# A change to a kernel

A Trainium2 kernel in raw Bass. Each change is traced through the code before it is run; then its result is given, and at the end why.

## The inputs

From the reference program:

~~~python
D_MODEL = 1024
BATCH = 1
SEQ = 256
DEPTH = 1
N_HEADS_DIL = 6
N_HEADS_MOBA = 6
N_HEADS_MEM = 4
N_HEADS_MIX = N_HEADS_DIL + N_HEADS_MOBA + N_HEADS_MEM
HEAD_DIM = D_MODEL // N_HEADS_MIX
W_DIL = N_HEADS_DIL * HEAD_DIM
W_MOBA = N_HEADS_MOBA * HEAD_DIM
W_MEM = N_HEADS_MEM * HEAD_DIM
MIX_WIDTH = W_DIL + W_MOBA + W_MEM
IN_WIDTH = 3 * W_DIL + 3 * W_MOBA + W_MEM
DIL_CONFIGS = ((128, 1), (512, 4), (2048, 16))
BAND_BLOCK = 128
MOBA_BLOCK = 256
MOBA_TOPK = 3
MOBA_QBLOCK = 128
MEM_LEN = 256
PEER_HEADS = 8
PEER_NKEYS = 128
PEER_EXPERTS = PEER_NKEYS * PEER_NKEYS
PEER_TOPK = 16
PEER_DKEY = 256
PEER_CHUNK = 128
RMS_EPS = 1e-6
NEG_INF = -1e30
DEPTH_2 = 2
CHUNK = 64
Q_BLOCK = 128
EPS = 1e-6
HEAD_DIM_2 = 64
FOX_HEADS = 8
FOX_W = FOX_HEADS * HEAD_DIM_2
SB_HEADS = 8
SB_W = SB_HEADS * HEAD_DIM_2
MLA_HEADS = 8
MLA_Q_RANK = 384
MLA_KV_RANK = 256
MLA_NOPE = 64
MLA_ROPE = 32
MLA_V = 64
MLA_W = MLA_HEADS * MLA_V
ROPE_BASE = 10000.0
N_BRANCH = 3
def setup_inputs(seed=0):
    out = dict(first_inputs(seed))
    for name, value in second_inputs(seed + 1).items():
        if name != "x":
            out[name + "_2"] = value
    return out
def setup_inputs(seed=0):
    import zlib
    import numpy as np
    out = dict(_drawn_inputs(seed))
    spreads = {}
    factors = {'qg_dil': 4.753,
     'kg_dil': 4.646,
     'qg_moba': 3.911,
     'kg_moba': 4.167,
     'qg_mem': 4.331,
     'kg_mem': 3.908,
     'g_memtok': 3.229,
     'og_dil': 3.725,
     'og_moba': 3.534,
     'og_mem': 4.26,
     'g_ffn': 2.944,
     'g_mix_2': 2.832,
     'b_ada_2': 5.403,
     'g_mla_q_2': 8.0,
     'w_mla_uq_2': 2.874,
     'g_mla_kv_2': 8.0}
    for name, (base, spread) in spreads.items():
        noise = np.random.default_rng([zlib.crc32(name.encode()), seed]).standard_normal(out[name].shape)
        drawn = base * np.exp(spread * noise) if base else spread * noise
        out[name] = jnp.asarray(drawn.astype(out[name].dtype))
    for name, factor in factors.items():
        out[name] = (out[name] * factor).astype(out[name].dtype)
    return out
~~~

## The kernel

This version passes the check below. Parts that the changes do not touch are left out, as marked.

~~~python
import math
from contextlib import ExitStack
import numpy as np
import concourse.bass as bass
from concourse import mybir
F32 = mybir.dt.float32
F32R = mybir.dt.float32r
U32 = mybir.dt.uint32
I32 = mybir.dt.int32
ALU = mybir.AluOpType
ACT = mybir.ActivationFunctionType
AX_X = mybir.AxisListType.X
P = 128
D = 1024
DC = D // P
S = 256
HD = 64
EPS = 1e-6
NEG = -1e30
SCALE = 1.0 / math.sqrt(HD)
MLA_SCALE = 96 ** -0.5
NLAYER = 2
FT = 22
NKEY = 128
LOWEST = -3.0e38
RING = 6
W_IN_QK, W_IN_V, MEM_K, MEM_V, W_OUT1, PEER_Q = 14, 8, 2, 2, 8, 16
ADA = 48
PEER_SLOTS = 2 * NKEY
S_QK = 0
S_V = S_QK + W_IN_QK
S_MEM = S_V + W_IN_V
S_OUT1 = S_MEM + MEM_K + MEM_V
S_PQ = S_OUT1 + W_OUT1
S_PEER = S_PQ + PEER_Q
S_LAYER = S_PEER + PEER_SLOTS
PEER_HALVES, FFN_HALVES = 2 * PEER_SLOTS, 6 * FT
L_F, L_FQK, L_FV, L_KR, L_QL, L_KVL, L_SQK, L_SV, L_UQ, L_UK, L_UV, L_GATE, L_WO, L_OUT, L_FFN, L_SLOTS = (
    int(x) for x in np.cumsum([0, 1, 8, 4, 2, 3, 2, 8, 4, 4, 2, 2, 24, 12, 8, 3 * FT]))
NSLOT = S_LAYER + NLAYER * L_SLOTS
assert S_LAYER % RING == 0 and L_SLOTS % RING == 0
T_QK, T_V, T_MEM, T_PQ, T_KEYS, T_TURN, T_LAYER = (
    int(x) for x in np.cumsum([0, W_IN_QK, 4, 4, PEER_Q, 8, 3]))
LT_F, LT_FQK, LT_FV, LT_KR, LT_QL, LT_KVL, LT_SQK, LT_SV, LT_UQ, LT_UK, LT_UV, LT_GATE, L_TILES = (
    int(x) for x in np.cumsum([0, 1, 8, 2, 2, 3, 2, 8, 2, 8, 4, 2, 24]))
assert L_TILES % 2 == 0
N_X, N_MEM, N_GROUP, N_PEER, N_LAYER, L_NORMS = 0, 1, 2, 5, 6, 4
LN_MIX, LN_CQ, LN_CKV, LN_FFN = range(4)
HEADS1, HEADS2, SBH = 16, 16, 8
M_OUT1, L_MIX = 8, 32
C_ONES, C_BONES, C_IDENT, C_TRI, C_CAUS, C_CHNK, C_SB01, C_SBNEG, C_IOTA, C_IOTA16, C_INV, C_KEEP = (
    int(x) for x in np.cumsum([0, 128, 128, 128, 128, 384, 384, 384, 384, 128, 16, 2]))
E_DIST, E_LOGM, E_COLS = 0, 384, 768
# ... lines 54 to 61 left out
    def rows(f):
        q = np.arange(S)[:, None]
        k = np.arange(S)[None, :]
        m = np.broadcast_to(f(q, k), (S, S))
        return np.concatenate([m[:P, :P], m[P:, :]], axis=1).astype(np.float32)
    def cols(f):
        k = np.arange(S)[:, None]
        q = np.arange(S)[None, :]
        m = np.broadcast_to(f(q, k), (S, S))
        return np.concatenate([m[:P, :], m[P:, P:]], axis=1).astype(np.float32)
# ... lines 72 to 82 left out
    def seen(q, k):
        d = q - k
        n = ((d >= 0) & (d <= 128)).astype(int) + ((d >= 0) & (d % 4 == 0)) + ((d >= 0) & (d % 16 == 0))
        return np.where(n > 0, np.log(np.maximum(n, 1)), NEG)
    early[:, E_LOGM:E_LOGM + 384] = rows(seen)
    return keep, early
def head_rows():
    sel = np.zeros((8, 8 * P), np.float32)
    for h in range(8):
        sel[h, h * P:(h + 1) * P] = 1
    return sel
SLOPES = [2.0 ** (-8.0 * n / 12) for n in range(1, 13)]
DIL_SLOPES, MOBA_SLOPES = SLOPES[0::2], SLOPES[1::2]
V_GMIX, V_GMEM, V_GQK, V_OG, V_GFFN, V_C, V_GFIN, V_B2, V_LAYER = (
    int(x) for x in np.cumsum([0, 8, 8, 16, 8, 8, 8, 8, 2]))
VL_GMIX, VL_GFFN, VL_GQ, VL_GKV, VL_BADA, VL_BF, VL_COLS = (
    int(x) for x in np.cumsum([0, 8, 8, 3, 2, 48, 1]))
VN = V_B2 + 0
VN = V_LAYER + NLAYER * VL_COLS
def build(nc, stream, consts, early, vecs, x_in, mem_in, keys_in, pos_in, cond_in, sel_in, ada_in, out):
    with ExitStack() as ctx:
        def sb(name, shape, dt=F32):
            return ctx.enter_context(nc.sbuf_tensor(name, shape, dt))
        def sem(name):
            return ctx.enter_context(nc.semaphore(name))
# ... lines 108 to 110 left out
        uT = sb("uT", [P, DC, S])
# ... lines 112 to 120 left out
        u_hi = nc.alloc_sbuf_tensor_at("u_hi", [P, DC, S], F32R, offset=sq_at)
        u_lo = nc.alloc_sbuf_tensor_at("u_lo", [P, DC, S], F32R, offset=uT_at)
# ... lines 123 to 133 left out
            def __init__(self):
                self.at = 0
            def __call__(self, *shape):
                n = int(np.prod(shape))
                v = arena[:, self.at:self.at + n]
                self.at += n
                assert self.at <= NKEY * S
                if len(shape) == 2:
                    v = v.rearrange("p (a b) -> p a b", a=shape[0])
                if len(shape) == 3:
                    v = v.rearrange("p (a b c) -> p a b c", a=shape[0], b=shape[1])
                return v
# ... lines 146 to 178 left out
        G = arena[:, :].rearrange("p (i t) -> p i t", i=NKEY)
# ... lines 180 to 201 left out
        gates = cut(24, S)
# ... lines 203 to 212 left out
        bank = [ctx.enter_context(nc.psum_tensor(f"bank{i}", [P, 512], F32)) for i in range(8)]
        ONES = cst[:, C_ONES:C_ONES + P]
        BONES = cst[:, C_BONES:C_BONES + P]
        IDENT = cst[:, C_IDENT:C_IDENT + P]
        TRI = cst[:, C_TRI:C_TRI + P]
# ... lines 218 to 231 left out
        tile_full = sem("tile_full")
# ... lines 233 to 255 left out
        usplit_ready = sem("normed_parts_ready")
# ... lines 257 to 292 left out
        def layer_col(n):
            return V_LAYER + n
        @block.sync
        def _(sp):
# ... lines 297 to 306 left out
            with sp.Fori(1, 1 + nfirst) as it:
                for s in range(RING):
                    sp.wait_ge(slot_begun, it * RING + (s + 2 - RING))
                    sp.dma_start(ring[:, s, :], stream[it * RING + s]).then_inc(loaded[s], 16)
            sp.wait_ge(mix_taken, M_OUT1)
            sp.dma_start(keysT, keys_in).then_inc(keys_loaded, 16)
            with sp.Fori(1 + nfirst, NSLOT // RING) as it:
                for s in range(RING):
                    sp.wait_ge(slot_begun, it * RING + (s + 2 - RING))
                    sp.dma_start(ring[:, s, :], stream[it * RING + s]).then_inc(loaded[s], 16)
            sp.wait_ge(fin_ready, 1)
            sp.dma_start(out, uT[:, :, :]).then_inc(stored, 16)
            sp.wait_ge(stored, 16)
        @block.tensor
        def _(pe):
            def slot(n, uses=0):
                pe.wait_ge(loaded[n % RING], (uses + (n // RING + 1)) * 16)
                return ring[:, n % RING, :]
            def free_bank(t, more=0):
                if not isinstance(more, int) or t >= 2:
                    pe.wait_ge(tile_out, more + (t - 1))
                return bank[t % 2]
            def linear(n, t, src, kc, uses=0, more=0, width=P):
                w = slot(n, uses)
                b = free_bank(t, more)
                for c in range(kc):
                    m = pe.matmul(b[0:width, 0:S], w[:, c * width:(c + 1) * width], src[:, c, :],
                                  start=c == 0, stop=c == kc - 1)
                    if c == 0:
                        m.then_inc(slot_begun, 1)
                m.then_inc(tile_full, 1)
                return m
            def tokens_major(n, t, src, kc, per, width, uses=0, more=0):
                for c in range(kc):
                    if c % per == 0:
                        w = slot(n + c // per, uses)
                    if c == 0:
                        pe.wait_ge(tile_out, more + t) if (t or not isinstance(more, int)) else None
                    for tt in range(2):
                        m = pe.matmul(bank[(t + tt) % 2][:, 0:width], src[:, c, tt * P:(tt + 1) * P],
                                      w[:, (c % per) * width:(c % per + 1) * width],
                                      start=c == 0, stop=c == kc - 1)
                        if c % per == 0 and tt == 0:
                            m.then_inc(slot_begun, 1)
                m.then_inc(tile_full, 2)
            def square_sum(k, chunks, more=0):
                pe.wait_ge(sq_ready, more + (k + 1))
                for c in range(chunks):
                    m = pe.matmul(bank[2][:, 0:S], ONES, sq[:, c, :], start=c == 0, stop=c == chunks - 1)
                m.then_inc(sum_ready, 1)
            def attention(heads, n0, pair0, kind, more=0, pmore=0):
                def c(m, v):
                    return m + v
                def scores(a):
                    pe.wait_ge(score_read, more + max(n0, n0 + a - 1)) if (a >= 2 or not isinstance(more, int)) else None
                    b = bank[2 + a % 2]
                    parts = kind(a)
                    for qt, lo, hi, col in ([(0, 0, 256, 0), (1, 0, 256, 256)] if heads[a][0]
                                            else [(0, 0, 128, 0), (1, 0, 256, 128)]):
                        for i, (lhs, rhs) in enumerate(parts):
                            m = pe.matmul(b[:, col:col + hi - lo], lhs(qt), rhs[:, lo:hi],
                                          start=i == 0, stop=i == len(parts) - 1)
                    m.then_inc(score_full, 1)
                def turn(a):
                    pe.wait_ge(prob_ready, more + n0 + a + 1)
                    if a >= 2 or not isinstance(more, int):
                        pe.wait_ge(pt_copied, more + max(n0, n0 + a - 1))
                    b, pr = bank[4 + a % 2], pr_sb[:, a % 3, :]
                    moves = ([(0, 0), (256, 128), (128, 256), (384, 384)] if heads[a][0]
                             else [(0, 0), (128, 128), (256, 256)])
                    for s, d in moves:
                        m = pe.transpose(b[:, d:d + P], pr[:, s:s + P], IDENT)
                    m.then_inc(pt_full, 1)
                def values(a):
                    full, v, h = heads[a]
                    pe.wait_ge(pt_copied, more + n0 + a + 1)
                    if a % 2 == 0 and (a >= 4 or not isinstance(pmore, int)):
                        pe.wait_ge(out_taken, pmore + max(pair0, pair0 + a // 2 - 1))
                    o = bank[6 + (a // 2) % 2][(a % 2) * HD:(a % 2 + 1) * HD, 0:S]
                    pt = pt_sb[:, a % 2, :]
                    pe.matmul(o, v[:, 0, h * HD:(h + 1) * HD], pt[:, 0:256], start=True, stop=False)
                    if full:
                        m = pe.matmul(o, v[:, 1, h * HD:(h + 1) * HD], pt[:, 256:512], start=False, stop=True)
                    else:
                        m = pe.matmul(o[:, P:S], v[:, 1, h * HD:(h + 1) * HD], pt[:, 256:384],
                                      start=False, stop=True)
                    m.then_inc(pv_full, 1)
                for a in range(len(heads) + 3):
                    if a < len(heads):
                        scores(a)
                    if 0 <= a - 2 < len(heads):
                        turn(a - 2)
                    if 0 <= a - 3:
                        values(a - 3)
# ... lines 401 to 419 left out
            def kind1(a):
                qt, kt, _, _, _, h = heads1[a]
                p0 = (h % 2) * HD
                return [(lambda q: qk[p0:p0 + HD, qt, q * P:(q + 1) * P], qk[p0:p0 + HD, kt, :])]
# ... lines 424 to 426 left out
            pe.wait_ge(og_ready, 1)
            def mix(n, j, src, kc, c0=0, uses=0, more=0, base=0):
                w = slot(n, uses)
                if j >= 2 or not isinstance(more, int):
                    pe.wait_ge(mix_taken, more + (j - 1))
                for c in range(kc):
                    m = pe.matmul(bank[4 + j % 2][:, 0:S], w[:, (c0 + c) * P:(c0 + c + 1) * P], src[:, c, :],
                                  start=c == 0, stop=c == kc - 1)
                    if c == 0 and c0 == 0:
                        m.then_inc(slot_begun, 1)
                m.then_inc(mix_full, 1)
# ... lines 438 to 445 left out
            for j in range(8):
                tt, g0 = j // 4, (j % 4) * 4
                b = free_bank(T_KEYS + j)
                for g in range(4):
                    side, h = (g0 + g) // 8, (g0 + g) % 8
                    m = pe.matmul(b[:, g * P:(g + 1) * P], qry[:, 2 * h + side, tt * P:(tt + 1) * P],
                                  keysT[:, g0 + g, :], start=True, stop=True)
                m.then_inc(tile_full, 1)
            pe.wait_ge(picks_ready, 1)
            for k in range(3):
                b = free_bank(T_TURN + k)
                for tt in range(2):
                    m = pe.transpose(b[:, tt * P:(tt + 1) * P], picks[:, k, tt, :], IDENT)
                m.then_inc(tile_full, 1)
            pe.wait_ge(tile_out, T_LAYER)
            pe.drain().then_inc(pg_full, 2)
            with pe.Fori(0, S // 8) as it:
# ... lines 463 to 469 left out
            def zero_sums():
                pe.wait_ge(acc_zero, 1)
                for b in range(4):
                    pe.matmul(bank[4 + b][:, :], act2[:, 0, 0:P], cst[:, C_IDENT:C_IDENT + 512],
                              start=True, stop=False, skip_group_check=True)
            def passes(h, before, outs, u, l, **flags):
                pe.wait_ge(lo_ready, before + (h + 1))
                for c in range(4):
                    cc = (h % 2) * 4 + c
                    hi = part_hi[:, h % 4, c * P:(c + 1) * P]
                    lo = part_lo[:, h % 4, c * P:(c + 1) * P]
                    o, first, last = outs(cc)
                    m = pe.matmul(o, hi, u(cc), start=first, stop=False, **flags)
                    if c == 0 and h % 2 == 0:
                        m.then_inc(slot_begun, 1)
                    m = pe.matmul(o, hi, l(cc), start=False, stop=False, **flags)
                    if c == 0:
                        m.then_inc(half_begun, 1)
                    m = pe.matmul(o, lo, u(cc), start=False, stop=last, **flags)
                return m
            def expert_act(i, k, turns):
                more = turns * 6
                if not isinstance(more, int) or i >= 2:
                    pe.wait_ge(gelu_done, more + i)
                for h in (2 * k, 2 * k + 1):
                    m = passes(h, turns * 24, lambda c: (bank[i % 2][:, 0:S], c == 0, c == DC - 1),
                               lambda c: u_hi[:, c, :], lambda c: u_lo[:, c, :])
                m.then_inc(a_full, 1)
            def expert_sum(i, k, turns):
                pe.wait_ge(w_ready, turns * 6 + (i + 1))
                for h in (2 * k, 2 * k + 1):
                    m = passes(h, turns * 24, lambda c: (bank[4 + c // 2][:, (c % 2) * S:(c % 2 + 1) * S], False, False),
                               lambda c: w_hi[:, i % 2, :], lambda c: w_lo[:, i % 2, :], skip_group_check=True)
                m.then_inc(y_step, 1)
            zero_sums()
            pe.wait_ge(pg_out, S // 4 + 2)
            pe.wait_ge(usplit_ready, 1)
            expert_act(0, 0, 0)
            with pe.Fori(0, (NKEY - 2) // 6) as it:
                for r in range(1, 7):
                    expert_act(r, 2 * r - 1, it)
# ... lines 511 to 515 left out
            with pe.Fori(0, NLAYER) as l:
                uses, tiles = l * (L_SLOTS // RING), l * L_TILES
                def lin(n, t, src, kc, width=P):
                    linear(S_LAYER + n, T_LAYER + t, src, kc, uses, tiles, width)
                square_sum(N_LAYER + LN_MIX, DC, l * L_NORMS)
                pe.wait_ge(u_ready, l * 2 + 4)
                lin(L_F, LT_F, uT, DC, 8)
                for j in range(8):
                    lin(L_FQK + j, LT_FQK + j, uT, DC)
                tokens_major(S_LAYER + L_FV, T_LAYER + LT_FV, uT, DC, 2, 512, uses, tiles)
                for n0, t0, k in ((L_KR, LT_KR, 2), (L_QL, LT_QL, 3), (L_KVL, LT_KVL, 2), (L_SQK, LT_SQK, 8)):
                    for j in range(k):
                        lin(n0 + j, t0 + j, uT, DC)
                tokens_major(S_LAYER + L_SV, T_LAYER + LT_SV, uT, DC, 2, 512, uses, tiles)
                square_sum(N_LAYER + LN_CQ, 3, l * L_NORMS)
                square_sum(N_LAYER + LN_CKV, 2, l * L_NORMS)
                pe.wait_ge(cq_ready, l + 1)
                for j in range(8):
                    w = slot(S_LAYER + L_UQ + j // 2, uses)
                    b = free_bank(T_LAYER + LT_UQ + j, tiles)
                    for c in range(3):
                        m = pe.matmul(b[:, 0:S], w[:, ((j % 2) * 3 + c) * P:((j % 2) * 3 + c + 1) * P], qlT[:, c, :],
                                      start=c == 0, stop=c == 2)
                        if c == 0 and j % 2 == 0:
                            m.then_inc(slot_begun, 1)
                    m.then_inc(tile_full, 1)
                for j in range(4):
                    w = slot(S_LAYER + L_UK + j // 2, uses)
                    b = free_bank(T_LAYER + LT_UK + j, tiles)
                    for c in range(2):
                        m = pe.matmul(b[:, 0:S], w[:, ((j % 2) * 2 + c) * P:((j % 2) * 2 + c + 1) * P], kvlT[:, c, :],
                                      start=c == 0, stop=c == 1)
                        if c == 0 and j % 2 == 0:
                            m.then_inc(slot_begun, 1)
                    m.then_inc(tile_full, 1)
                tokens_major(S_LAYER + L_UV, T_LAYER + LT_UV, kvlT, 2, 1, 512, uses, tiles)
                with pe.Fori(0, 24 // RING) as it:
                    for s in range(RING):
                        linear(S_LAYER + L_GATE + s, T_LAYER + LT_GATE + s, uT, DC, uses + it, tiles + it * RING)
                pe.wait_ge(cum_ready, l + 1)
                pe.wait_ge(sel_loaded, 16)
                pe.wait_ge(rot_ready, l + 1)
                def kind2(a):
                    h = a % 8
                    p0, r0 = (h % 2) * HD, (h % 4) * 32
                    if a < 8:
                        return [(lambda q: fqk[p0:p0 + HD, h // 2, q * P:(q + 1) * P], fqk[p0:p0 + HD, 4 + h // 2, :]),
                                (lambda q: sel[0:8, h * P:(h + 1) * P], ncum[0:8, 1, :])]
                    return [(lambda q: uq[p0:p0 + HD, h // 2, q * P:(q + 1) * P], ukT[p0:p0 + HD, h // 2, :]),
                            (lambda q: qrT[r0:r0 + 32, h // 4, q * P:(q + 1) * P], krT[r0:r0 + 32, 0, :])]
                attention([(False, f_v if a < 8 else m_v, a % 8) for a in range(16)], HEADS1, 8, kind2,
                          l * HEADS2, l * 12)
                def sb_z(b):
                    if b >= 2:
                        pe.wait_ge(z_copied, l * SBH + b - 1)
                    else:
                        pe.wait_ge(score_read, l * HEADS2 + HEADS1 + HEADS2)
                    p0 = (b % 2) * HD
                    q, k = sqk[p0:p0 + HD, b // 2, :], sqk[p0:p0 + HD, 4 + b // 2, :]
                    o = bank[2 + b % 2]
                    pe.matmul(o[:, 0:256], k[:, 0:P], q, start=True, stop=True)
                    pe.matmul(o[:, 256:384], k[:, P:S], q[:, P:S], start=True, stop=True).then_inc(z_full, 1)
                def sb_suffix(b):
                    pe.wait_ge(sp_ready, l * SBH + b + 1)
                    if b >= 2:
                        pe.wait_ge(ex_ready, l * SBH + b - 1)
                    o, s_ = bank[4 + b % 2], sp_sb[:, b % 3, :]
                    pe.matmul(o[:, 256:384], TRI, s_[:, 256:384], start=True, stop=True)
                    pe.matmul(o[:, 0:256], TRI, s_[:, 0:256], start=True, stop=False)
                    pe.matmul(o[:, P:S], ONES, s_[:, 256:384], start=False, stop=True).then_inc(c_full, 1)
                def sb_values(b):
                    pe.wait_ge(a_ready, l * SBH + b + 1)
                    if b % 2 == 0:
                        pe.wait_ge(out_taken, l * 12 + 8 + 8 + max(0, b // 2 - 1))
                    o = bank[6 + (b // 2) % 2][(b % 2) * HD:(b % 2 + 1) * HD, 0:S]
                    a_ = e_sb[:, b % 3, :]
                    pe.matmul(o, s_v[:, 0, b * HD:(b + 1) * HD], a_[:, 0:256], start=True, stop=False)
                    pe.matmul(o[:, P:S], s_v[:, 1, b * HD:(b + 1) * HD], a_[:, 256:384],
                              start=False, stop=True).then_inc(sbpv_full, 1)
                for b in range(SBH + 2):
                    if b < SBH:
                        sb_z(b)
                    if 0 <= b - 1 < SBH:
                        sb_suffix(b - 1)
                    if b >= 2:
                        sb_values(b - 2)
                for br in range(3):
                    if br == 0:
                        pe.wait_ge(out_taken, l * 12 + 8 + 12)
                    for j in range(8):
                        mix(S_LAYER + L_WO + br * 4 + j // 2, M_OUT1 + br * 8 + j, yT[:, br * 4:br * 4 + 4, :], 4,
                            (j % 2) * 4, uses, l * L_MIX)
                pe.wait_ge(merged_ready, l + 1)
                for j in range(8):
                    mix(S_LAYER + L_OUT + j, M_OUT1 + 24 + j, merged, DC, 0, uses, l * L_MIX)
                square_sum(N_LAYER + LN_FFN, DC, l * L_NORMS)
                pe.wait_ge(usplit_ready, l + 2)
                before = l * FFN_HALVES + PEER_HALVES
                def ffn_in(k, b, before):
                    for h in (2 * k, 2 * k + 1):
                        m = passes(h, before, lambda c: (bank[b][:, 0:S], c == 0, c == DC - 1),
                                   lambda c: u_hi[:, c, :], lambda c: u_lo[:, c, :])
                    return m
                def ffn_up(f, k, more, before):
                    if f >= 2:
                        pe.wait_ge(silu_done, more + (f - 1))
                    ffn_in(k, 2 * (f % 2), before).then_inc(g_full, 1)
                    if f >= 2:
                        pe.wait_ge(h_ready, more + (f - 1))
                    ffn_in(k + 1, 1 + 2 * (f % 2), before).then_inc(up_full, 1)
                def ffn_down(f, k, more, before):
                    pe.wait_ge(h_ready, more + (f + 1))
                    for h in (2 * k, 2 * k + 1):
                        m = passes(h, before,
                                   lambda c: (bank[4 + c // 2][:, (c % 2) * S:(c % 2 + 1) * S], False, False),
                                   lambda c: w_hi[:, f % 2, :], lambda c: w_lo[:, f % 2, :], skip_group_check=True)
                    m.then_inc(d_step, 1)
                ffn_up(0, 0, l * FT, before)
                pe.wait_ge(mix_taken, l * L_MIX + M_OUT1 + L_MIX)
                pe.wait_ge(acc_zero, l + 2)
                for b in range(4):
                    pe.matmul(bank[4 + b][:, :], wgt2[:, 1, 0:P], cst[:, C_IDENT:C_IDENT + 512],
                              start=True, stop=False, skip_group_check=True)
                ffn_up(1, 2, l * FT, before)
                ffn_down(0, 4, l * FT, before)
                with pe.Fori(0, (FT - 2) // 2) as it:
                    for r in (2, 3):
                        ffn_up(r, 3 * r - 1, l * FT + it * 2, before + it * 12)
                        ffn_down(r - 1, 3 * r + 1, l * FT + it * 2, before + it * 12)
                ffn_down(FT - 1, 3 * FT - 1, l * FT, before)
            square_sum(N_LAYER + NLAYER * L_NORMS, DC)
        @block.scalar
        def _(act):
            def evict(t, dst, more=0, func=ACT.Copy, scale=1.0, bias=0.0, width=S, rows=P, cols=None):
                act.wait_ge(tile_full, more + (t + 1))
                src = bank[t % 2][0:rows, 0:width]
                return act.activation(dst, src, func, scale=scale, bias=bias).then_inc(tile_out, 1)
            def take_root(k, width, more=0):
                act.wait_ge(sum_ready, more + (k + 1))
                act.activation(root[:, 0:S], bank[2][:, 0:S], ACT.Sqrt, scale=1.0 / width,
                               bias=small[:, 0:1]).then_inc(root_ready, 1)
            def attention(fulls, n0, more=0):
                def exps(a):
                    act.wait_ge(max_ready, more + n0 + a + 1)
                    if a >= 3 or not isinstance(more, int):
                        act.wait_ge(pt_full, more + max(n0, n0 + a - 2))
                    w = 256 if fulls[a] else 128
                    for qt in range(2):
                        lo, hi = (0, w) if qt == 0 else (w, w + 256)
                        m = act.activation(pr_sb[:, a % 3, lo:hi], sc_sb[:, a % 3, lo:hi], ACT.Exp,
                                           bias=small[:, 8 + 2 * (a % 3) + qt:9 + 2 * (a % 3) + qt],
                                           accum_out=small[:, 16 + 2 * (a % 3) + qt:17 + 2 * (a % 3) + qt])
                    m.then_inc(exp_done, 1)
                def copy(a):
                    act.wait_ge(pt_full, more + n0 + a + 1)
                    if a >= 2 or not isinstance(more, int):
                        act.wait_ge(pv_full, more + max(n0, n0 + a - 1))
                    w = 512 if fulls[a] else 384
                    act.activation(pt_sb[:, a % 2, 0:w], bank[4 + a % 2][:, 0:w], ACT.Copy).then_inc(pt_copied, 1)
                for a in range(len(fulls) + 2):
                    if a < len(fulls):
                        exps(a)
                    if a >= 2:
                        copy(a - 2)
# ... lines 680 to 720 left out
            def gelu(i, more):
                act.wait_ge(a_full, more + (i + 1))
                if not isinstance(more, int) or i >= 2:
                    act.wait_ge(w_ready, more + (i - 1))
                act.activation(act2[:, i % 2, :], bank[i % 2][:, 0:S], ACT.Gelu).then_inc(gelu_done, 1)
            def split_slot(n, k, uses, before):
                act.wait_ge(loaded[n % RING], (uses + (n // RING + 1)) * 16)
                for h in (2 * k, 2 * k + 1):
                    if h >= 4 or not isinstance(before, int):
                        act.wait_ge(half_begun, before + (h - 2))
                    act.activation(part_hi[:, h % 4, :], ring[:, n % RING, (h % 2) * 512:(h % 2 + 1) * 512],
                                   ACT.Copy).then_inc(hi_ready, 1)
            def high_parts(k, turns):
                split_slot(S_PEER + k, k, turns * 2, turns * 24)
# ... lines 735 to 741 left out
            def fetch_ada(r, it):
                act.wait_ge(ada_used, it * 6 + (r + 1))
                act.dma_start(ada_w, ada_in[it * 6 + r]).then_inc(ada_loaded, 16)
            with act.Fori(0, NLAYER * ADA // 6) as it:
                for r in range(6):
                    fetch_ada(r, it)
                    high_parts(2 * r + 4, it)
                    gelu(2 + r, it * 6)
                    high_parts(2 * r + 5, it)
            with act.Fori(NLAYER * ADA // 6, (NKEY - 2) // 6) as it:
                for r in range(6):
                    high_parts(2 * r + 4, it)
# ... lines 754 to 759 left out
            with act.Fori(0, NLAYER) as l:
                tiles = l * L_TILES
                def ev(t, dst, **kw):
                    return evict(T_LAYER + t, dst, tiles, **kw)
                take_root(N_LAYER + LN_MIX, D, l * L_NORMS)
                ev(LT_F, fb[0:8, 0, :], rows=8, func=ACT.Identity, bias=small[0:8, 1:2])
                for j in range(8):
                    ev(LT_FQK + j, fqk[:, j, :], scale=SCALE if j < 4 else 1.0)
                for tt in range(2):
                    ev(LT_FV + tt, f_v[:, tt, :], width=512)
                for j in range(2):
                    ev(LT_KR + j, kr_raw[:, j, :])
                for j in range(3):
                    ev(LT_QL + j, qlT[:, j, :])
                for j in range(2):
                    ev(LT_KVL + j, kvlT[:, j, :])
                act.activation(fb[0:8, 1, :], fb[0:8, 0, :], ACT.Abs)
                act.drain()
                act.activation(fb[0:8, 2, :], fb[0:8, 1, :], ACT.Exp, scale=-1.0)
                act.drain()
                act.activation(fb[0:8, 3, :], fb[0:8, 2, :], ACT.Ln, bias=1.0).then_inc(f_ready, 1)
                for j in range(8):
                    ev(LT_SQK + j, sqk[:, j, :], scale=SCALE if j < 4 else 1.0)
                for tt in range(2):
                    ev(LT_SV + tt, s_v[:, tt, :], width=512)
                take_root(N_LAYER + LN_CQ, 384, l * L_NORMS)
                take_root(N_LAYER + LN_CKV, 256, l * L_NORMS)
                for j in range(8):
                    ev(LT_UQ + j, uq[:, j, :], scale=MLA_SCALE)
                for j in range(4):
                    ev(LT_UK + j, ukT[:, j, :])
                for tt in range(2):
                    ev(LT_UV + tt, m_v[:, tt, :], width=512)
                with act.Fori(0, 24 // RING) as it:
                    for s in range(RING):
                        evict(T_LAYER + LT_GATE + s, gates[:, bass.ds(it * RING + s, 1), :].rearrange("p a b -> p (a b)"),
                              tiles + it * RING, func=ACT.Sigmoid)
                attention([False] * 16, HEADS1, l * HEADS2)
                def sb_logs(b):
                    act.wait_ge(abs_ready, l * SBH + b + 1)
                    e = e_sb[:, b % 3, :]
                    act.activation(e, e, ACT.Exp, scale=-1.0)
                    act.drain()
                    act.activation(e, e, ACT.Ln, bias=1.0).then_inc(ln_ready, 1)
                def sb_exp(b):
                    act.wait_ge(ex_ready, l * SBH + b + 1)
                    act.activation(e_sb[:, b % 3, :], z_sb[:, b % 3, :], ACT.Exp).then_inc(a_ready, 1)
                for b in range(SBH + 1):
                    if b < SBH:
                        sb_logs(b)
                    if b >= 1:
                        sb_exp(b - 1)
                take_root(N_LAYER + LN_FFN, D, l * L_NORMS)
                def silu(f, more):
                    act.wait_ge(g_full, more + (f + 1))
                    if f >= 2:
                        act.wait_ge(h_ready, more + (f - 1))
                    act.activation(act2[:, f % 2, :], bank[2 * (f % 2)][:, 0:S], ACT.Silu).then_inc(silu_done, 1)
                uses, before = l * (L_SLOTS // RING), l * FFN_HALVES + PEER_HALVES
                def ffn_high(k, it=0):
                    split_slot(S_LAYER + L_FFN + k, k, uses + it, before + it * 12)
                for k in range(5):
                    ffn_high(k)
                    if k in (2, 4):
                        silu(k // 2 - 1, l * FT)
                with act.Fori(0, (FT - 2) // 2) as it:
                    for r in (2, 3):
                        for k in range(3 * r - 1, 3 * r + 2):
                            ffn_high(k, it)
                        silu(r, l * FT + it * 2)
                ffn_high(3 * FT - 1)
            take_root(N_LAYER + NLAYER * L_NORMS, D)
        @block.vector
        def _(v):
            def squares(src, chunks):
                v.tensor_tensor(sq[:, 0:chunks, :], src, src, ALU.mult).then_inc(sq_ready, 1)
# ... lines 836 to 849 left out
            def attention(heads, n0, pair0, mask, dst, more=0, pmore=0):
                def top(a):
                    v.wait_ge(score_full, more + n0 + a + 1)
                    if a >= 3 or not isinstance(more, int):
                        v.wait_ge(exp_done, more + max(n0, n0 + a - 2))
                    v.memset(small[:, 63:64], 0.0)
                    full = heads[a]
                    w = 256 if full else 128
                    mx = small[:, 24 + 2 * (a % 3):26 + 2 * (a % 3)]
                    b = bank[2 + a % 2]
                    if full:
                        v.tensor_copy(sc_sb[:, a % 3, :], b[:, :])
                        m = v.tensor_reduce(mx, b[:, :].rearrange("p (q k) -> p q k", q=2), AX_X, ALU.max)
                    else:
                        for qt in range(2):
                            lo, hi = (0, w) if qt == 0 else (w, w + 256)
                            m = v.tensor_tensor_reduce(sc_sb[:, a % 3, lo:hi], b[:, lo:hi], mask(a)[:, lo:hi],
                                                       1.0, LOWEST, ALU.add, ALU.max, mx[:, qt:qt + 1])
                    m.then_inc(score_read, 1)
                    v.drain()
                    v.tensor_scalar(small[:, 8 + 2 * (a % 3):10 + 2 * (a % 3)], mx, -1.0, None, ALU.mult)\
                        .then_inc(max_ready, 1)
                def normalise(a):
                    v.wait_ge(exp_done, more + n0 + a + 1)
                    r = small[:, 32 + 2 * (a % 3):34 + 2 * (a % 3)]
                    v.reciprocal(r, small[:, 16 + 2 * (a % 3):18 + 2 * (a % 3)])
                    v.drain()
                    w = 256 if heads[a] else 128
                    for qt in range(2):
                        lo, hi = (0, w) if qt == 0 else (w, w + 256)
                        pr = pr_sb[:, a % 3, lo:hi]
                        m = v.tensor_scalar(pr, pr, r[:, qt:qt + 1], None, ALU.mult)
                    m.then_inc(prob_ready, 1)
                def take(a):
                    v.wait_ge(pv_full, more + n0 + a + 1)
                    v.tensor_copy(dst(a // 2), bank[6 + (a // 2) % 2][:, 0:S]).then_inc(out_taken, 1)
                for a in range(len(heads) + 4):
                    if a < len(heads):
                        top(a)
                    if 0 <= a - 1 < len(heads):
                        normalise(a - 1)
                    if 0 <= a - 4 < len(heads) and (a - 4) % 2:
                        take(a - 4)
# ... lines 893 to 929 left out
            def add_mix(j, more, gate):
                v.wait_ge(mix_full, more + (j + 1))
                jj = j % 8
                if gate is None:
                    return v.tensor_tensor(xT[:, jj, :], bank[4 + j % 2][:, 0:S], xT[:, jj, :], ALU.add)\
                        .then_inc(mix_taken, 1)
                return v.scalar_tensor_tensor(xT[:, jj, :], bank[4 + j % 2][:, 0:S], gate(jj), xT[:, jj, :],
                                              ALU.mult, ALU.add).then_inc(mix_taken, 1)
# ... lines 938 to 998 left out
            v.tensor_tensor(picks[:, 2, :, :].rearrange("p t (h k) -> p (t h) k", h=8), bests.rearrange("p a b c -> p (a b) c"),
                            gsum.rearrange("p a b -> p (a b)").unsqueeze(2).to_broadcast([P, 16, 16]),
                            ALU.mult).then_inc(picks_ready, 1)
            v.wait_ge(tile_out, T_LAYER)
            with v.Fori(0, S // 8) as it:
                for q in range(2):
# ... lines 1005 to 1019 left out
            v.drain()
            v.tensor_tensor(u_lo[:, :, :], uT[:, :, :], u_hi[:, :, :], ALU.subtract).then_inc(usplit_ready, 1)
            def rest_of_slot(n, k, before):
                for h in (2 * k, 2 * k + 1):
                    v.wait_ge(hi_ready, before + (h + 1))
                    v.tensor_tensor(part_lo[:, h % 4, :], ring[:, n % RING, (h % 2) * 512:(h % 2 + 1) * 512],
                                    part_hi[:, h % 4, :], ALU.subtract).then_inc(lo_ready, 1)
            def low_parts(k, turns):
                rest_of_slot(S_PEER + k, k, turns * 24)
            def weigh(i, more, gi):
                v.wait_ge(gelu_done, more + (i + 2))
                if not isinstance(more, int) or i >= 2:
                    v.wait_ge(y_step, more + (i - 1))
                v.tensor_tensor(wgt2[:, i % 2, :], act2[:, i % 2, :], gi, ALU.mult)
                v.drain()
                v.tensor_copy(w_hi[:, i % 2, :], wgt2[:, i % 2, :])
                v.drain()
                v.tensor_tensor(w_lo[:, i % 2, :], wgt2[:, i % 2, :], w_hi[:, i % 2, :], ALU.subtract)\
                    .then_inc(w_ready, 1)
# ... lines 1039 to 1075 left out
            MAGIC = 12582912.0
# ... lines 1077 to 1098 left out
            with v.Fori(0, NLAYER) as l:
                def lv(n, w=1):
                    return vec[:, bass.ds(l * VL_COLS + (V_LAYER + n), w)]
                def flat(a):
                    return a.rearrange("p a b -> p (a b)")
                def modc(n):
                    return flat(mod[:, bass.ds(l, 1), n:n + 1])
# ... lines 1106 to 1111 left out
                v.drain()
                norm(N_LAYER + LN_MIX, xT[:, :, :], lambda c: gm[:, c:c + 1], uT, DC, l * L_NORMS, u_ready,
                     lambda c: vec[:, c:c + 1])
                v.wait_ge(f_ready, l + 1)
                v.scalar_tensor_tensor(fb[0:8, 4, :], fb[0:8, 0, :], 0.0, fb[0:8, 3, :], ALU.min, ALU.subtract)
                v.drain()
                v.tensor_tensor_scan(ncum[0:8, 0, :], tab[0:8, 5, :],
# ... lines 1119 to 1121 left out
                v.wait_ge(rope_ready, 1)
                v.wait_ge(tile_out, l * L_TILES + T_LAYER + LT_KVL + 2)
                v.tensor_tensor(kr_raw[:, 0, :], kr_raw[:, 0, :], cosT[:, :], ALU.mult)
                v.tensor_tensor(kr_raw[:, 1, :], kr_raw[:, 1, :], sinT[:, :], ALU.mult)
                v.drain()
                v.tensor_tensor(krT[:, 0, :], kr_raw[:, 0, :], kr_raw[:, 1, :], ALU.add)
                norm(N_LAYER + LN_CQ, qlT, lambda c: small[:, 2 + c:3 + c], qlT, 3, l * L_NORMS)
                v.drain()
                norm(N_LAYER + LN_CKV, kvlT, lambda c: small[:, 5 + c:6 + c], kvlT, 2, l * L_NORMS, cq_ready)
                v.wait_ge(tile_out, l * L_TILES + T_LAYER + LT_UQ + 8)
                for k in range(2):
                    v.tensor_tensor(uq[:, 4 + k, :], uq[:, 4 + k, :], cosT[:, :], ALU.mult)
                    v.tensor_tensor(uq[:, 6 + k, :], uq[:, 6 + k, :], sinT[:, :], ALU.mult)
                v.drain()
                for k in range(2):
                    m = v.tensor_tensor(qrT[:, k, :], uq[:, 4 + k, :], uq[:, 6 + k, :], ALU.add)
                m.then_inc(rot_ready, 1)
                attention([False] * 16, HEADS1, 8,
                          lambda a: cst[:, C_CAUS:C_CAUS + 384] if a < 8 else cst[:, C_CHNK:C_CHNK + 384],
                          lambda p: yT[:, p, :], l * HEADS2, l * 12)
                def take_z(b):
                    v.wait_ge(z_full, l * SBH + b + 1)
                    if b >= 3:
                        v.wait_ge(sbpv_full, l * SBH + b - 2)
                    z = z_sb[:, b % 3, :]
                    v.tensor_copy(z, bank[2 + b % 2][:, 0:384]).then_inc(z_copied, 1)
                    v.drain()
                    v.scalar_tensor_tensor(e_sb[:, b % 3, :], z, -1.0, z, ALU.mult, ALU.max).then_inc(abs_ready, 1)
                def softplus(b):
                    v.wait_ge(ln_ready, l * SBH + b + 1)
                    z, s_ = z_sb[:, b % 3, :], sp_sb[:, b % 3, :]
                    if b >= 3:
                        v.wait_ge(c_full, l * SBH + b - 2)
                    v.scalar_tensor_tensor(s_, z, 0.0, e_sb[:, b % 3, :], ALU.max, ALU.add)
                    v.drain()
                    v.tensor_tensor(s_, s_, cst[:, C_SB01:C_SB01 + 384], ALU.mult)
                    v.tensor_tensor(z, z, cst[:, C_SBNEG:C_SBNEG + 384], ALU.add)
                    v.drain().then_inc(sp_ready, 1)
                def exponent(b):
                    v.wait_ge(c_full, l * SBH + b + 1)
                    z = z_sb[:, b % 3, :]
                    v.tensor_tensor(z, z, bank[4 + b % 2][:, 0:384], ALU.subtract).then_inc(ex_ready, 1)
                take_z(0)
                for b in range(SBH + 2):
# ... lines 1166 to 1175 left out
                for br in range(3):
                    for j in range(8):
                        jj = br * 8 + j
                        v.wait_ge(mix_full, l * L_MIX + M_OUT1 + jj + 1)
                        if jj == 0:
                            v.wait_ge(tile_out, l * L_TILES + T_LAYER + L_TILES)
                        dst = merged[:, j, :] if br == 0 else prod[:, 0, :]
                        v.tensor_tensor(dst, bank[4 + jj % 2][:, 0:S], gates[:, jj, :], ALU.mult).then_inc(mix_taken, 1)
                        if br:
                            v.drain()
# ... lines 1186 to 1190 left out
                v.drain()
                norm(N_LAYER + LN_FFN, xT[:, :, :], lambda c: gm[:, 8 + c:9 + c], uT, DC, l * L_NORMS, u_ready,
                     lambda c: vec[:, 24 + c:25 + c])
                v.memset(wgt2[:, 1, 0:P], 0.0)
                v.drain().then_inc(acc_zero, 1)
                v.tensor_copy(u_hi[:, :, :], uT[:, :, :])
                v.drain()
                v.tensor_tensor(u_lo[:, :, :], uT[:, :, :], u_hi[:, :, :], ALU.subtract).then_inc(usplit_ready, 1)
                def hidden(f, more):
                    v.wait_ge(up_full, more + (f + 1))
                    v.wait_ge(silu_done, more + (f + 1))
                    if f >= 2:
                        v.wait_ge(d_step, more + (f - 1))
                    v.tensor_tensor(wgt2[:, f % 2, :], bank[1 + 2 * (f % 2)][:, 0:S], act2[:, f % 2, :], ALU.mult)
                    v.drain()
                    v.tensor_copy(w_hi[:, f % 2, :], wgt2[:, f % 2, :])
                    v.drain()
                    v.tensor_tensor(w_lo[:, f % 2, :], wgt2[:, f % 2, :], w_hi[:, f % 2, :], ALU.subtract)\
                        .then_inc(h_ready, 1)
                def ffn_low(k, it=0):
                    rest_of_slot(S_LAYER + L_FFN + k, k, l * FFN_HALVES + PEER_HALVES + it * 12)
                for k in range(6):
                    ffn_low(k)
                    if k in (3, 5):
                        hidden(k // 2 - 1, l * FT)
                with v.Fori(0, (FT - 2) // 2) as it:
                    for r in (2, 3):
                        for k in range(3 * r, 3 * r + 3):
                            ffn_low(k, it)
                        hidden(r, l * FT + it * 2)
                v.wait_ge(d_step, l * FT + FT)
                for c in range(DC):
                    v.scalar_tensor_tensor(xT[:, c, :], bank[4 + c // 2][:, (c % 2) * S:(c % 2 + 1) * S],
                                           vec[:, 40 + c:41 + c], xT[:, c, :], ALU.mult, ALU.add)
                v.drain()
            norm(N_LAYER + NLAYER * L_NORMS, xT[:, :, :], lambda c: vec[:, V_GFIN + c:V_GFIN + c + 1], uT, DC, 0,
                 fin_ready)
def feature_tile(w):
    k, m = w.shape
    return w.reshape(k // P, P, m).transpose(1, 0, 2).reshape(P, -1)
def weight_stream(i):
    out = np.zeros((NSLOT, P, 1024), np.float32)
    at = [0]
    def put(block):
        out[at[0], :, :block.shape[1]] = block
        at[0] += 1
    def tiles(w, per=1):
        for j in range(0, w.shape[1], P * per):
            put(np.concatenate([feature_tile(w[:, j + t * P:j + (t + 1) * P]) for t in range(per)], axis=1))
    def chunks(w, per):
        for c in range(0, w.shape[0], P * per):
            put(feature_tile(w[c:c + P * per]))
# ... lines 1243 to 1262 left out
    for l in range(NLAYER):
# ... lines 1264 to 1268 left out
        tiles(np.tile(kr, (1, 4)))
        tiles(np.tile(np.concatenate([kr[:, 16:], kr[:, :16]], axis=1), (1, 4)))
# ... lines 1271 to 1295 left out
def columns(a):
    return a.reshape(-1, P).T
def vectors(i):
    out = np.zeros((P, VN), np.float32)
    def put(at, a):
        out[:a.shape[0], at:at + a.shape[1]] = a
# ... lines 1302 to 1304 left out
    for n, k in (("qg_dil", 3), ("kg_dil", 3), ("qg_moba", 3), ("kg_moba", 3), ("qg_mem", 2), ("kg_mem", 2)):
        put(at, np.tile(i[n][0], (k, 2)).T)
# ... lines 1307 to 1320 left out
def token_chunks(a):
    return np.ascontiguousarray(a.T.reshape(DC, P, S).transpose(1, 0, 2))
def kernel(**inputs):
# ... lines 1324 to 1342 left out
    args = [nc.dram_tensor(n, a.shape, mybir.dt.from_np(a.dtype), kind="ExternalInput").ap() for n, a in arrays.items()]
    out = nc.dram_tensor("out_dram", (P, DC, S), F32, kind="ExternalOutput").ap()
# ... lines 1345 to 1349 left out
~~~

## The check

Each version is built for the chip and then run in the instruction-level simulator with its race detector on. The run must end, and the outputs must be finite and agree with the reference within bounds. A version can fail by a data race, a semaphore race, a deadlock, NaN or inf, wrong values, a read of memory that it has not written, or a refusal by the build. The simulator fills memory that was never written with NaN and refuses most reads of bytes that still belong to an earlier tile.

## Change 1, to the kernel above

~~~diff
--- before.py
+++ after.py
@@ -34,7 +34,8 @@
 S_PQ = S_OUT1 + W_OUT1
 S_PEER = S_PQ + PEER_Q
 S_LAYER = S_PEER + PEER_SLOTS
-PEER_HALVES, FFN_HALVES = 2 * PEER_SLOTS, 6 * FT
+PEER_HALVES, GATE_HALVES, FFN_HALVES = 2 * PEER_SLOTS, 2 * 24, 6 * FT
+L_HALVES = GATE_HALVES + FFN_HALVES
 L_F, L_FQK, L_FV, L_KR, L_QL, L_KVL, L_SQK, L_SV, L_UQ, L_UK, L_UV, L_GATE, L_WO, L_OUT, L_FFN, L_SLOTS = (
     int(x) for x in np.cumsum([0, 1, 8, 4, 2, 3, 2, 8, 4, 4, 2, 2, 24, 12, 8, 3 * FT]))
 NSLOT = S_LAYER + NLAYER * L_SLOTS
@@ -549,9 +550,15 @@
                             m.then_inc(slot_begun, 1)
                     m.then_inc(tile_full, 1)
                 tokens_major(S_LAYER + L_UV, T_LAYER + LT_UV, kvlT, 2, 1, 512, uses, tiles)
+                pe.wait_ge(usplit_ready, l * 2 + 2)
                 with pe.Fori(0, 24 // RING) as it:
                     for s in range(RING):
-                        linear(S_LAYER + L_GATE + s, T_LAYER + LT_GATE + s, uT, DC, uses + it, tiles + it * RING)
+                        b = free_bank(T_LAYER + LT_GATE + s, tiles + it * RING)
+                        for h in (2 * s, 2 * s + 1):
+                            m = passes(h, l * L_HALVES + it * 12 + PEER_HALVES,
+                                       lambda c: (b[:, 0:S], c == 0, c == DC - 1),
+                                       lambda c: u_hi[:, c, :], lambda c: u_lo[:, c, :])
+                        m.then_inc(tile_full, 1)
                 pe.wait_ge(cum_ready, l + 1)
                 pe.wait_ge(sel_loaded, 16)
                 pe.wait_ge(rot_ready, l + 1)
@@ -609,8 +616,8 @@
                 for j in range(8):
                     mix(S_LAYER + L_OUT + j, M_OUT1 + 24 + j, merged, DC, 0, uses, l * L_MIX)
                 square_sum(N_LAYER + LN_FFN, DC, l * L_NORMS)
-                pe.wait_ge(usplit_ready, l + 2)
-                before = l * FFN_HALVES + PEER_HALVES
+                pe.wait_ge(usplit_ready, l * 2 + 3)
+                before = l * L_HALVES + (PEER_HALVES + GATE_HALVES)
                 def ffn_in(k, b, before):
                     for h in (2 * k, 2 * k + 1):
                         m = passes(h, before, lambda c: (bank[b][:, 0:S], c == 0, c == DC - 1),
@@ -788,12 +795,22 @@
                     ev(LT_UQ + j, uq[:, j, :], scale=MLA_SCALE)
                 for j in range(4):
                     ev(LT_UK + j, ukT[:, j, :])
+                uses = l * (L_SLOTS // RING)
+                def gate_high(k, it=0):
+                    split_slot(S_LAYER + L_GATE + k, k, uses + it, l * L_HALVES + it * 12 + PEER_HALVES)
+                gate_high(0)
+                gate_high(1)
                 for tt in range(2):
                     ev(LT_UV + tt, m_v[:, tt, :], width=512)
-                with act.Fori(0, 24 // RING) as it:
+                with act.Fori(0, 24 // RING - 1) as it:
                     for s in range(RING):
+                        gate_high(s + 2, it)
                         evict(T_LAYER + LT_GATE + s, gates[:, bass.ds(it * RING + s, 1), :].rearrange("p a b -> p (a b)"),
                               tiles + it * RING, func=ACT.Sigmoid)
+                for j in range(24 - RING, 24):
+                    if j + 2 < 24:
+                        gate_high(j + 2)
+                    ev(LT_GATE + j, gates[:, j, :], func=ACT.Sigmoid)
                 attention([False] * 16, HEADS1, l * HEADS2)
                 def sb_logs(b):
                     act.wait_ge(abs_ready, l * SBH + b + 1)
@@ -815,7 +832,7 @@
                     if f >= 2:
                         act.wait_ge(h_ready, more + (f - 1))
                     act.activation(act2[:, f % 2, :], bank[2 * (f % 2)][:, 0:S], ACT.Silu).then_inc(silu_done, 1)
-                uses, before = l * (L_SLOTS // RING), l * FFN_HALVES + PEER_HALVES
+                before = l * L_HALVES + (PEER_HALVES + GATE_HALVES)
                 def ffn_high(k, it=0):
                     split_slot(S_LAYER + L_FFN + k, k, uses + it, before + it * 12)
                 for k in range(5):
@@ -1136,6 +1153,12 @@
                 for k in range(2):
                     m = v.tensor_tensor(qrT[:, k, :], uq[:, 4 + k, :], uq[:, 6 + k, :], ALU.add)
                 m.then_inc(rot_ready, 1)
+                v.tensor_copy(u_hi[:, :, :], uT[:, :, :])
+                v.drain()
+                v.tensor_tensor(u_lo[:, :, :], uT[:, :, :], u_hi[:, :, :], ALU.subtract).then_inc(usplit_ready, 1)
+                with v.Fori(0, 24 // RING) as it:
+                    for s in range(RING):
+                        rest_of_slot(S_LAYER + L_GATE + s, s, l * L_HALVES + it * 12 + PEER_HALVES)
                 attention([False] * 16, HEADS1, 8,
                           lambda a: cst[:, C_CAUS:C_CAUS + 384] if a < 8 else cst[:, C_CHNK:C_CHNK + 384],
                           lambda p: yT[:, p, :], l * HEADS2, l * 12)
@@ -1208,7 +1231,7 @@
                     v.tensor_tensor(w_lo[:, f % 2, :], wgt2[:, f % 2, :], w_hi[:, f % 2, :], ALU.subtract)\
                         .then_inc(h_ready, 1)
                 def ffn_low(k, it=0):
-                    rest_of_slot(S_LAYER + L_FFN + k, k, l * FFN_HALVES + PEER_HALVES + it * 12)
+                    rest_of_slot(S_LAYER + L_FFN + k, k, l * L_HALVES + (PEER_HALVES + GATE_HALVES) + it * 12)
                 for k in range(6):
                     ffn_low(k)
                     if k in (3, 5):
~~~

### Trace

1. The diff, in order.
 - Constants: `GATE_HALVES` = 48, `FFN_HALVES` = 132, `L_HALVES` = 180, `PEER_HALVES` = 512.
 - Tensor queue, gates: waits `usplit_ready`, then runs `passes` over `part_hi`, `part_lo`, `u_hi`, `u_lo` into `bank[t % 2]`. Touches `lo_ready`, `half_begun`, `slot_begun`, `tile_out`, `tile_full`.
 - Tensor queue, FFN: `usplit_ready` target and `before` are rebased.
 - Scalar queue, gates: `gate_high(0)`, `gate_high(1)` are placed ahead of the two `LT_UV` evictions. The gate loop is cut to 3 trips, each evict preceded by `gate_high(s + 2, it)`, and the last six tiles are unrolled.
 - Scalar queue, FFN: `before` rebased, `uses` moved up.
 - Vector queue: the split of `uT` into `u_hi`/`u_lo`, then 24 `rest_of_slot` calls before `attention`; `ffn_low` rebased.

2. Constants. The cumulative sums give `S_LAYER` = 306, `L_UK` = 36, `L_UV` = 38, `L_GATE` = 40, `T_LAYER` = 49, `LT_UQ` = 28, `LT_UK` = 36, `LT_UV` = 40, `LT_GATE` = 42, `L_TILES` = 66. Gate slot 0 is stream slot 346, ring place 346 % 6 = 4. The gate loop advances 6 slots and 12 halves a trip, matching `uses + it` and `it * 12`. Halves 0 to 47 of a layer are gates and 48 to 179 are FFN, so `before` for the FFN at `l` = 0 is 560. That agrees in all three queues.

3. `usplit_ready`. One increment comes from the expert stage, then two per layer. At `l` = 0 the gates wait for 2 and the FFN for 3; at `l` = 1 they wait for 4 and 5. The targets match the increments.

4. Does the split destroy bytes still wanted? `u_lo` is allocated at `offset=uT_at`, so it overlays `uT`, and `u_hi` overlays `sq` at `sq_at`. Before the split, Vector has passed `v.wait_ge(tile_out, l * L_TILES + T_LAYER + LT_UQ + 8)`. Scalar evicts in tile order after `tile_full`, so every projection reading `uT` through `LT_SV` has completed. The later `UK` and `UV` products read `kvlT`. The `sq` reads for CQ and CKV precede the `UQ` products, and the Trainium skill (TensorE: Matmul & The Clock Gate) states that matmuls complete in program order. The next writer of `sq` and `uT` is the FFN norm, after `v.wait_ge(tile_out, l * L_TILES + T_LAYER + L_TILES)`. The drain between copy and subtract orders the read of `u_hi`. No fault arises there from the printed lines.

5. Ring reuse. The loader of slot n waits for `slot_begun` of n-4, meaning slot n-5 has begun. For split slots, slot n-5 begins only after `lo_ready` for its first half, so the Scalar and Vector reads of slot n-6 are over. Slot 346 needs slot 341 begun, the last `UQ` slot; slot 347 needs slot 342, the first `UK` slot. Both have begun by the time the `UK` evictions finish, so the `loaded` waits in `gate_high(0)` and `gate_high(1)` can be met.

6. Scalar at `l` = 0, after `ev(LT_UK + 3)`. The evictions so far bring `tile_out` to 49 + 40 = 89. Now `gate_high(0)` calls `split_slot(..., 0, ..., before)` with `before` = 512 held as a loop expression. The guard is `if h >= 4 or not isinstance(before, int)`, so the wait is emitted for small h too.
 - h = 0: `half_begun` >= 510.
 - h = 1: >= 511.
 The expert stage makes 512 increments, one per half, so both are met.

7. `gate_high(1)`, k = 1.
 - h = 2: `half_begun` >= 512, met.
 - h = 3: `half_begun` >= 513. This needs one gate half begun, since the previous stage supplies exactly 512.
 Who supplies number 513? Only `passes` with gate h = 0, through `if c == 0: m.then_inc(half_begun, 1)`.

8. Can the tensor queue reach that matmul while Scalar stands at h = 3? `tokens_major` for `LT_UV` waits for `tile_out` >= 49 + 40 = 89, which holds, and it fills tiles 89 and 90 with `then_inc(tile_full, 2)`. The wait for `usplit_ready` >= 2 depends on Vector, which needs only `tile_out` >= 49 + 36 = 85 and earlier facts, so it passes. Next is `b = free_bank(T_LAYER + LT_GATE + s, tiles + it * RING)` with t = 91. It emits `pe.wait_ge(tile_out, more + (t - 1))`, which is `tile_out` >= 90.

9. Is there another source for the ninetieth `tile_out`? Tile number 89 is the first `UV` tile. Its increment comes from `ev(LT_UV + tt, m_v[:, tt, :], width=512)` with tt = 0, which in the new Scalar program follows `gate_high(1)`. Vector's printed code in this layer only waits on `tile_out`. Scalar executes its program in order, so that eviction cannot pass a blocked wait.

10. The cycle is therefore closed. Scalar waits for `half_begun` 513 before evicting the first `UV` tile. TensorE waits for that eviction, `tile_out` 90, before the first gate half that gives `half_begun` 513. Vector in `rest_of_slot` gets `hi_ready` for halves 0, 1 and 2, then waits for half 3 and cannot help.

11. Could the rest of the schedule mean the same offset is normally harmless? In the loop at `s` = 0, `gate_high(2)` covers h = 4 and 5 and needs `half_begun` >= 512 + 3, half 2 begun. That is gate tile 1, t = 92, needing `tile_out` >= 91, both `UV` tiles, already evicted there. At middle `s` = 3, h = 11 needs half 8 begun, tile 4, which needs gate tiles through 2 evicted, true before evicting 3. The last `gate_high(23)` at j = 21 needs tile 22 begun, which needs tiles through 20. Those are consistent; only the preamble is one eviction too early. The FFN preamble has no such link, because `ffn_up(0, ...)` begins half 0 without a `tile_out` wait.

12. Remaining places. Bank use by gates is `bank[t % 2]` over columns 0:S, one group per tile, freed by `free_bank`, so parity is kept. `b` in the lambda is consumed within the same iteration. The placement of `part_hi` and `part_lo` is in lines left out; nothing printed shows them overlapping attention buffers, and the stall comes before that matters.

13. Weighing. The stall in steps 6 to 10 is met in the first layer on every schedule, since it depends on program order and exact counts rather than timing. No race or numeric fault shows earlier. The forecast is a hang, with Scalar on `half_begun` 513 and TensorE on `tile_out` 90.

Verdict before the run: it deadlocks (chance of passing: 3 in 100).

### Result

The version deadlocked.

~~~text
DeadlockException: Deadlock detected!
simulate(): machine quiescent with 7 timeline(s) still parked — deadlock:
  Core 0: ACT waits for PE, PE waits for ACT.
  The program has branches, so an instruction said to be still to come may never run.
  Core 0: ACT is stuck at I-4209 (Activation, kernel.py:738): half_slot_begun (Sem140) is 512 and must be >= 513. PE I-2011 (Matmult, kernel.py:486) would add 1, but comes 2 instructions after I-7154, where PE is stuck; 35 more instructions would add to it.
  Core 0: PE is stuck at I-7154 (FusedRegOps, just before kernel.py:483): tile_evicted (Sem120) is 89 and must be >= 90. ACT I-4014 (Activation, kernel.py:659) adds 1 on each pass of its loop, and ACT is stuck in that loop at I-4209; 53 more instructions would add to it.
  Core 0: PL is stuck at I-7124 (EventSemaphore): barrier_Pool_Activation_PE_DVE_SP_gather (Sem96) is 0 and must be >= 4. ACT I-7115 (Drain, just after kernel.py:662) would add 1, but comes 311 instructions after I-4209, where ACT is stuck; 3 more instructions would add to it.
  Core 0: SP is stuck at I-7137 (FusedRegOps, just before kernel.py:317): slot_begun (Sem106) is 346 and must be >= 347. PE I-1529 (Matmult, kernel.py:334) adds 1 on each pass of its loop, and PE is stuck in that loop at I-7154; 77 more instructions would add to it.
  Core 0: DVE is stuck at I-6306 (TensorTensor, kernel.py:1042): high_parts_ready (Sem141) is 515 and must be >= 516. ACT I-4196 (Activation, kernel.py:738) adds 1 on each pass of its loop, and ACT is stuck in that loop at I-4209; 47 more instructions
~~~

## Trying a fix

Steps 7 to 10 found it: ACT has `half_slot_begun` 512, needing 513; PE has `tile_evicted` 89, needing 90; DVE's 515 against 516 is the missing half 3. `gate_high(1)` must follow at least the first of the `LT_UV` evictions. `gate_high(0)` may stay, since earlier halves satisfy it. The message is cut inside DVE's entry.

~~~diff
--- before.py
+++ after.py
@@ -800,7 +800,7 @@
                     split_slot(S_LAYER + L_GATE + k, k, uses + it, l * L_HALVES + it * 12 + PEER_HALVES)
                 gate_high(0)
-                gate_high(1)
                 for tt in range(2):
                     ev(LT_UV + tt, m_v[:, tt, :], width=512)
+                gate_high(1)
                 with act.Fori(0, 24 // RING - 1) as it:
                     for s in range(RING):
~~~

Both `UV` tiles are now evicted before half 3 waits, so `tile_out` reaches 91 and TensorE can begin gate half 0, already split by `gate_high(0)`. The same count holds at `l` = 1, where 692 halves precede the gates. Order and number of the splits are unchanged. The remaining risk is a placement in the left-out lines: `part_hi` or `part_lo` might share bytes with a tensor still live beside the gates, which the stall would have hidden. Chance of passing: 82 in 100.

The patched version passed the check.

The run confirms that the stall is gone, that both layers finish and that the outputs agree with the reference; the patched version was not run on a chip. The patch cures the fault. It gives up splitting the second gate slot ahead of the `LT_UV` evictions, and keeps the rest of the change. By the code, the call between the two evictions would also do; that was not run. The forecast's aliasing risk concerned left-out lines.

## Why change 1 failed

The deciding rule comes from the code: a queue cannot pass its own unmet wait, so two queues stop when each needs an increment that stands behind the other's wait. Before the change, Scalar's gate section held evictions alone, and the gate matmuls waited for `loaded` and `tile_out`, never for a split, so no `LT_UV` eviction stood behind a wait for gate progress; a gate eviction waited only for `tile_full` of its own tile. The Trainium skill (Debugging Trainium Hangs) lists unsatisfiable semaphore waits as a cause of hangs, so a chip would hang too; not run.

The trace in hindsight. The forecast of a hang was right, and steps 6 to 10 decided it. Recounting `S_LAYER` = 306, `T_LAYER` = 49, the ring places and the trips of step 11 gives the same numbers. The patched version keeps the offsets and counts of steps 2, 3, 5 and 11, so its pass supports them in the simulator. Steps 4 and 12 rested partly on left-out allocation lines for `sq_at`, `uT_at`, `part_hi` and `part_lo`. The pass showed no second fault behind the stall.

To carry over. When a prefetch that waits on a consumer's progress is placed ahead of evictions on the same queue, work out its exact wait target. Then check whether the matmul that supplies it first needs a bank freed by one of those later evictions.
